# Hybrid HGRN and S5 token mixer with gated convolutional feed-forward

A Trainium2 kernel in Tile, and a series of changes to it. Each change is traced through the code, then its result is given.

The kernel normalises 1040 tokens and projects them with weights split into high and low float32r parts, three matmuls per product. A head loop runs projection steps from `main_steps` and, between them, turns of the generators `hgrn_mix` (chunked gated linear attention) and `s5_half` (state-space halves), whose results go to the DRAM tiles `yb_d` and `y_d`. Output projections then form `ht`, and the feed-forward part walks `GROUPS` of hidden blocks, summing the down-projection in PSUM and folding it into `ht`. TensorE multiplies and transposes, ScalarE evacuates and applies functions, VectorE and Pool do elementwise work, and most DMAs are issued from Sync. Tile derives the semaphores from tile accesses and gives each tag a fixed number of slots.

## The inputs

The reference program's inputs, by name, type and shape:

~~~text
x: float32 [1, 1024, 1024]
meta_tokens: float32 [16, 1024]
mix_norm_g: float32 [1, 1024]
w_in: float32 [1, 1024, 7168]
ssm_lambda_re: float32 [1, 64, 64]
ssm_lambda_im: float32 [1, 64, 64]
ssm_log_dt: float32 [1, 64]
ssm_b_re: float32 [1, 64, 64, 16]
ssm_b_im: float32 [1, 64, 64, 16]
ssm_c_re: float32 [1, 64, 16, 64]
ssm_c_im: float32 [1, 64, 16, 64]
ssm_d: float32 [1, 1024]
ssm_w_glu: float32 [1, 1024, 1024]
w_ssm_proj: float32 [1, 1024, 1024]
hgrn_lb_logits: float32 [2, 1024]
hgrn_norm_g: float32 [1, 128]
w_hgrn_proj: float32 [1, 1024, 1024]
w_out: float32 [1, 1024, 1024]
ffn_norm_g: float32 [1, 1024]
w_up: float32 [1, 1024, 5632]
conv_w: float32 [1, 3, 5632]
conv_b: float32 [1, 5632]
w_down: float32 [1, 2816, 1024]
final_norm_g: float32 [1024]
~~~

## The kernel

This version passes the check below. Parts that the changes do not touch are left out, as marked.

~~~python
import math
from contextlib import ExitStack
import concourse.bass as bass
import concourse.tile as tile
from concourse import mybir
from concourse.masks import make_identity
from concourse._compat import with_exitstack
F32 = mybir.dt.float32
F32R = mybir.dt.float32r
I32 = mybir.dt.int32
U8 = mybir.dt.uint8
BF16 = mybir.dt.bfloat16
AF = mybir.ActivationFunctionType
ALU = mybir.AluOpType
MUL, ADD, SUB, MAX, MIN = ALU.mult, ALU.add, ALU.subtract, ALU.max, ALU.min
DRAM = bass.MemoryType.DRAM
PSUM = bass.MemoryType.PSUM
P = 128
D = 1024
NK = D // P
NM = 16
NT = D + NM
T0 = 14
N1 = NT - T0
FF = 2816
NF = FF // P
EPS = 1e-6
TC = 8
NC = NT // TC
NTL = [(0, 344), (344, 344), (688, 352)]
N1L = [(0, 342), (342, 342), (684, 342)]
HB = 528
NJ0 = 4
NHH = 12
KN = 640
NGATE = (3, 1, 1, 1, 1, 1, 1, 1, 6)
NWARM = 9
MAGIC = 12582912.0
LOG2E = 1.4426950408889634
LN2H = 0.693145751953125
LN2L = 1.42860682030941723212e-6
PI2A = 6.28125
# ... lines 43 to 48 left out
):
    nc = tc.nc
    WQ = nc.sync
    V, S, G, PE, SY = nc.vector, nc.scalar, nc.gpsimd, nc.tensor, nc.sync
    def tt(e, o, a, b, op):
        e.tensor_tensor(out=o, in0=a, in1=b, op=op)
    def ts(e, o, a, s1, op0, s2=None, op1=None):
        if op1 is None:
            e.tensor_scalar(out=o, in0=a, scalar1=s1, scalar2=None, op0=op0)
        else:
            e.tensor_scalar(out=o, in0=a, scalar1=s1, scalar2=s2, op0=op0, op1=op1)
    def stt(e, o, a, s, b, op0, op1):
        e.scalar_tensor_tensor(out=o, in0=a, scalar=s, in1=b, op0=op0, op1=op1)
    def act(o, i, f, **kw):
        S.activation(out=o, in_=i, func=f, **kw)
    def scan(o, a, b, init, op0, op1):
        V.tensor_tensor_scan(out=o, data0=a, data1=b, initial=init, op0=op0, op1=op1)
    def bc(ap, ax, shape):
        return ap.unsqueeze(ax).to_broadcast(shape)
    const = ctx.enter_context(tc.tile_pool(name="const", bufs=1))
    wpool = ctx.enter_context(tc.tile_pool(name="wpool", bufs=2))
    psums = [tc.alloc_tile_pool(name="psum1", bufs=1, space=PSUM)]
    dram = ctx.enter_context(tc.tile_pool(name="dram", bufs=1, space=DRAM))
    def cst(shape, name, dt=F32):
        return const.tile(shape, dt, name=name)
    def pj():
        return psums[-1].tile([P, 512], F32, tag="pj", name="pj", bufs=7 if len(psums) == 1 else 3)
    def sm():
        return psums[-1].tile([P, 512], F32, tag="sm", name="sm", bufs=1 if len(psums) == 1 else 5)
    phase1 = ExitStack()
    phase1.enter_context(tc.manual_schedule())
    ident = cst([P, P], "ident")
    make_identity(nc, ident)
    ones1 = cst([P, 1], "ones1")
    G.memset(ones1, 1.0)
    g1s, g2s = cst([P, NK], "g1s"), cst([P, NK], "g2s")
    SY.dma_start(g1s, g1)
    def rsqrt(y, v, t, h):
        ts(V, y.bitcast(I32), v.bitcast(I32), 1, ALU.logical_shift_right)
        ts(V, y.bitcast(I32), y.bitcast(I32), -1.0, MUL, float(0x5F3759DF), ADD)
        ts(V, h, v, -0.5, MUL)
        for _ in range(3):
            tt(V, t, y, y, MUL)
            tt(V, t, t, h, MUL)
            stt(V, y, t, 1.5, y, ADD, MUL)
    def token_rstd(acc, n, dst, pool):
        nt = (n + P - 1) // P
        last = n - (nt - 1) * P
        ps = sm()
        for i in range(nt):
            m = min(P, n - P * i)
            for j, a in enumerate(acc):
                PE.matmul(
                    ps[:m, i : i + 1], a[:, P * i : P * i + m], ones1, start=(j == 0), stop=(j == len(acc) - 1)
                )
        v, y, t, h = (pool.tile([P, 9], F32, name=f"tr{j}_{n}", tag=f"tr{j}") for j in range(4))
# ... lines 105 to 120 left out
    def step(g, n=1):
        for _ in range(n):
            next(g, None)
    def load_raw(src):
        raw = wpool.tile([P, NK, P], F32, tag="wr", name="wr")
        WQ.dma_start(raw, src)
        return raw
    def load_w(src):
        return split_w(load_raw(src))
    def split_w(raw):
        hi = wpool.tile([P, NK, P], F32R, tag="wh", name="wh")
        lo = wpool.tile([P, NK, P], F32R, tag="wl", name="wl")
        S.copy(out=hi, in_=raw)
        tt(V, lo, raw, hi.bitcast(F32), SUB)
        return hi, lo
    def proj_tile(hl, ah, al, off, s, l):
        hi, lo = hl
        ps = pj()
        n = 0
        for k in range(NK):
            for w, x in ((hi, ah), (hi, al), (lo, ah)):
                PE.matmul(
                    ps[:, :l], w[:, k, :], x[:, k, off + s : off + s + l], start=(n == 0), stop=(n == 3 * NK - 1)
                )
                n += 1
        return ps[:, :l]
    def proj_steps(src, ah, al, off, tiles, evac):
        hl = load_w(src)
        for s, l in tiles:
            evac(proj_tile(hl, ah, al, off, s, l), s, l)
            yield
    def proj(*a):
        for _ in proj_steps(*a):
            pass
    slot_a = tc.alloc_tile_pool(name="slot_a", bufs=1, side="right")
    ah = slot_a.tile([P, NK, NT], F32R, name="ah")
    al = slot_a.tile([P, NK, NT], F32R, name="al")
    u_d = [dram.tile([P, TC, NC], F32, name=f"u_d{b}") for b in range(NK)]
    y_d = [dram.tile([P, TC, NC - 1], F32, name=f"y_d{b}") for b in range(NK)]
    yb_d = [dram.tile([P, N1], F32, name=f"yb_d{b}") for b in range(NK)]
    ga_d = [dram.tile([P, N1], F32, name=f"ga_d{b}") for b in range(2 * NK)]
    t_d = [dram.tile([P, 32, NC], F32, name=f"t_d{i}") for i in range(3)]
    ap_d = dram.tile([TC, 2, 64, 64], F32, name="ap_d")
    s5c = tc.alloc_tile_pool(name="s5c", bufs=1)
    XK = s5c.tile([P, 64, 9], F32, name="XK")
    YK = s5c.tile([P, 64, 9], F32, name="YK")
    X2 = s5c.tile([P, 64], F32, name="X2")
    Y2 = s5c.tile([P, 64], F32, name="Y2")
    r8 = s5c.tile([P, 64], F32, name="r8")
    mV = s5c.tile([P, HB], BF16, name="mV")
    mC = s5c.tile([P, HB], BF16, name="mC")
    mE = s5c.tile([P, HB], BF16, name="mE")
    cmask = s5c.tile([P, P], U8, name="cmask")
    lbs = s5c.tile([P, 2, NK], F32, name="lbs")
    c0 = s5c.tile([P, NK], F32, name="c0")
    c1 = s5c.tile([P, NK], F32, name="c1")
    hgh = s5c.tile([P, 1], F32, name="hgh")
    dds = s5c.tile([16, 64], F32, name="dds")
    p1 = tc.alloc_tile_pool(name="p1", bufs=1, side="right")
    p0 = tc.alloc_tile_pool(name="p0", bufs=1)
    accs = [p0.tile([P, NT], F32, name=f"acc{i}") for i in range(2)]
    rstd = p0.tile([P, NT], F32, name="rstd")
    def masks():
# ... lines 184 to 189 left out
        G.memset(mC[:, 0:1], 1.0)
        G.memset(mC[:, 16:528].rearrange("p (a b) -> p a b", b=128)[:, :, 0:1], 1.0)
        G.memset(mE[:, 16:528].rearrange("p (a b) -> p a b", b=128)[:, :, 127:128], 1.0)
        G.memset(mE[:, 15:16], 1.0)
        cmf = p1.tile([P, P], F32, name="cmf")
        G.memset(cmf, 1.0)
        for r in range(4):
            R = slice(32 * r, 32 * r + 32)
            G.affine_select(
                out=cmf[R, 0:32], in_=cmf[R, 0:32], pattern=[[1, 32]], compare_op=ALU.is_ge, fill=0.0, base=0,
                channel_multiplier=-1,
            )
        V.tensor_copy(out=cmask, in_=cmf)
    def small_consts():
        SY.dma_start(lbs, lbl)
        SY.dma_start(hgh, hgn)
        SY.dma_start(dds, dd)
        yield
        ts(V, hgh, hgh, 0.5, MUL)
        df = p1.tile([P, NK], F32, name="lbdf")
        tt(V, df, lbs[:, 0, :], lbs[:, 1, :], SUB)
        act(df, df, AF.Tanh, scale=0.5)
        ts(V, df, df, 0.5, MUL, 0.5, ADD)
        ts(V, c0, df, 0.5, MUL, 0.5, ADD)
        ts(V, c1, df, -0.5, MUL, 0.5, ADD)
    def cmul(e, orr, oi, ar, ai, br, bi, t1, t2):
        tt(e, t1, ar, br, MUL)
        tt(e, t2, ai, bi, MUL)
        tt(e, orr, t1, t2, SUB)
        tt(e, t1, ar, bi, MUL)
        tt(e, t2, ai, br, MUL)
        tt(e, oi, t1, t2, ADD)
    def s5_params():
        W = 160
        def pt(name):
            return p1.tile([P, W], F32, name=name)
        EP = p1.tile([P, 8, 2, 32], F32, name="EP")
# ... lines 227 to 232 left out
        def exp_(o, x):
            ts(V, x, x, -87.0, MAX, 88.0, MIN)
            ts(V, n, x, LOG2E, MUL, MAGIC, ADD)
            ts(V, n, n, -MAGIC, ADD)
            stt(V, r, n, -LN2H, x, MUL, ADD)
            stt(V, r, n, -LN2L, r, MUL, ADD)
            cs = [1.0 / math.factorial(i) for i in range(8)]
            ts(V, q, r, cs[7], MUL)
            for i in range(6, 0, -1):
                stt(V, q, q, cs[i], r, ADD, MUL)
            ts(V, q, q, 1.0, ADD)
            ts(V, r.bitcast(I32), n, 127.0, ADD, 8388608.0, MUL)
# ... lines 245 to 254 left out
        for c in (PI2A, PI2B, PI2C):
            stt(V, th, n, -c, th, MUL, ADD)
        ts(V, th, th, 0.5, MUL)
        h2, sn, cs = pt("h2"), pt("sn"), pt("cs")
# ... lines 259 to 262 left out
        for i in range(5, 0, -1):
            stt(V, sn, sn, sc[i], h2, ADD, MUL)
        stt(V, sn, sn, 1.0, th, ADD, MUL)
        yield
        ts(V, cs, h2, cc[7], MUL)
        for i in range(6, 0, -1):
            stt(V, cs, cs, cc[i], h2, ADD, MUL)
        ts(V, cs, cs, 1.0, ADD)
        stt(V, q, sn, 2.0, cs, MUL, MUL)
# ... lines 272 to 278 left out
        for i in range(10):
            c, s = e[-1]
            if i < 2:
                nx = p1.tile([P, 2, 32], F32, name=f"ex{i}")
# ... lines 283 to 301 left out
        pw = p1.tile([P, 2, 9, W], F32, name="pw")
        t1 = p1.tile([P, 4, W], F32, name="pt1")
        t2 = p1.tile([P, 4, W], F32, name="pt2")
# ... lines 305 to 333 left out
        LO, HI = slice(0, 64), slice(64, 128)
# ... lines 335 to 347 left out
        apw = p1.tile([64, 2, TC, 64], F32, name="apw")
# ... lines 349 to 355 left out
    def s5_tables(EP, a, e):
        tC = tb.tile([P, 16, NC], F32, name=f"tC{a}")
        tS = tb.tile([P, 16, NC], F32, name=f"tS{a}")
        t1 = tb.tile([P, 16, 32], F32, name=f"t1{a}")
        t2 = tb.tile([P, 16, 32], F32, name=f"t2{a}")
# ... lines 361 to 384 left out
    def by_j(t):
        return t.rearrange("p (c j) -> p c j", j=TC)
    uts = [p1.tile([P, TC, NC], F32, tag="ut", name="ut", bufs=3) for _ in range(2)]
    def part(ut, s, l):
        return ut.rearrange("p j c -> p c j")[:, s // TC : (s + l) // TC, :]
# ... lines 390 to 394 left out
    def w3(pool, n):
        return [pool.tile([P, NK, P], d, tag=t, name=t, bufs=n) for t, d in (("wr", F32), ("wh", F32R), ("wl", F32R))]
    def banks():
        return [pj() for _ in NTL]
    w01 = [w3(p0, 1), w3(wpool, 2)]
    pss = [banks(), banks()]
    xrs = [p0.tile([P, NT], F32, name=f"xr{k}") for k in range(NK)]
    def chunk(w3_, pst, k):
        raw, hi, lo = w3_
        for n, (w, x) in enumerate(((hi, ah), (lo, ah), (hi, al))):
            for ps, (s, l) in zip(pst, NTL):
                PE.matmul(
                    ps[:, :l], w[:, k, :], x[:, k, s : s + l], start=(k == 0 and n == 0), stop=(k == NK - 1 and n == 2)
                )
    def b01(i, k):
        chunk(w01[i], pss[i], k)
    def evac_u(ut, pst):
        for ps, (s, l) in zip(pst, NTL):
            S.copy(out=part(ut, s, l), in_=by_j(ps[:, :l]))
    def split_into(w3_):
        raw, hi, lo = w3_
        S.copy(out=hi, in_=raw)
        tt(V, lo, raw, hi.bitcast(F32), SUB)
    def square(k):
        on_pool = k in (0, 2, 4)
        a = accs[0 if on_pool else 1]
        d = a if k < 2 else p0.tile([P, NT], F32, tag="sq", name="sq", bufs=2)
        if on_pool:
            tt(G, d, xrs[k], xrs[k], MUL)
        else:
            act(d, xrs[k], AF.Square)
        if k > 1:
            tt(G if on_pool else V, a, a, d, ADD)
    def x_cols(k):
        return NTL if k < 2 else [(0, NT)]
# ... lines 430 to 470 left out
    def scale_out(i):
        u0 = uts[i].rearrange("p j c -> p c j")
        tt(V, u0, u0, by_j(rstd), MUL)
        SY.dma_start(u_d[i], uts[i])
    def renorm(k):
        S.copy(out=ah[:, k, :], in_=xrs[k])
        tt(V, al[:, k, :], xrs[k], ah[:, k, :].bitcast(F32), SUB)
# ... lines 478 to 491 left out
    for i in (2, 3):
        uts.append(p1.tile([P, TC, NC], F32, tag="ut", name="ut", bufs=3))
# ... lines 494 to 499 left out
    def u_tile(b, ut, s, l):
        S.copy(out=part(ut, s, l), in_=by_j(proj_tile(hl, ah, al, 0, s, l)))
    hpa = tc.alloc_tile_pool(name="hpa", bufs=1, reuse_waits="tile")
    tb = tc.alloc_tile_pool(name="tb", bufs=1, side="right")
    step(consts)
    for b in range(4, NK):
        if b > 4:
            hl = load_w(wi[b])
        ut = p1.tile([P, TC, NC], F32, tag="ut", name="ut", bufs=3)
# ... lines 509 to 515 left out
    def full(h, name):
        return hps[h % 2].tile([P, NT + 1], F32, tag="hf", name=name, bufs=4)
    def half(name):
        return hps[1].tile([P, HB], F32, tag="hh", name=name, bufs=NHH)
    def ev_copy(dst):
        def f(ps, s, l):
            S.copy(out=dst[:, s : s + l], in_=ps)
        return f
    def ev_tanh(dst):
        def f(ps, s, l):
            act(dst[:, s : s + l], ps, AF.Tanh, scale=0.5)
        return f
    def hgrn_proj_in(h, st):
        vT, f, q, gt = (full(h, n) for n in ("vT", "f", "q", "gt"))
        st.extend((q, f, vT, gt))
        def ev_silu(ps, s, l):
            th = hpa.tile([P, 342], F32, tag="hs", name="th", bufs=3)
            act(th, ps, AF.Tanh, scale=0.5)
            S.copy(out=gt[:, s : s + l], in_=ps)
            stt(V, gt[:, s : s + l], th, 1.0, gt[:, s : s + l], ADD, MUL)
        yield from proj_steps(wi[24 + h], ah, al, 0, NTL, ev_copy(vT))
        yield from proj_steps(wi[16 + h], ah, al, 0, NTL, ev_tanh(f))
        G.memset(f[:, NT : NT + 1], 0.0)
        act(f[:, 0:NT], f[:, 0:NT], AF.Identity, scale=c1[:, h : h + 1], bias=c0[:, h : h + 1])
        yield from proj_steps(wi[8 + h], ah, al, T0, N1L, ev_copy(q))
        yield from proj_steps(wi[32 + h], ah, al, T0, N1L, ev_silu)
    def chunks(ap):
        return ap.rearrange("p (n b) -> p n b", n=4)
    def o_norm(po, n, m, gt, cols, carry_o0=None):
        ss = hps[1].tile([P, 4], F32, tag="n0", name="ss", bufs=2)
        junk = half("junk")
        for i in range(n):
            act(junk[:m, 0:P], po[:m, i * P : (i + 1) * P], AF.Square, accum_out=ss[:m, i : i + 1])
        y, t, hh = (hps[1].tile([P, 4], F32, tag=f"n{j}", name=f"n{j}", bufs=2) for j in (1, 2, 3))
        ts(V, ss[:m, :n], ss[:m, :n], 1.0 / P, MUL, EPS, ADD)
        rsqrt(y[:m, :n], ss[:m, :n], t[:m, :n], hh[:m, :n])
        on = half("on")
        tt(
            V, on[:m, : n * P].rearrange("p (n b) -> p n b", n=n), po[:m, : n * P].rearrange("p (n b) -> p n b", n=n),
            bc(y[:m, :n], 2, [m, n, P]), MUL,
        )
        def fin():
            pb = sm()
            for i in range(n):
                PE.transpose(pb[:, i * m : (i + 1) * m], on[:m, i * P : (i + 1) * P], ident[:m, :m])
            g = gt[:, cols : cols + n * m]
            stt(V, g, pb[:, : n * m], hgh, g, MUL, MUL)
        return fin
    def hgrn_mix(h, hh, carry, q, f, vT, gt):
        if True:
# ... lines 566 to 580 left out
            W4 = Wp[:, 16:528].rearrange("p (a b) -> p a b", b=32)
            Rt, Qb, ko = half("R"), half("Qb"), half("ko")
            R4 = Rt[:, 0:512].rearrange("p (a b) -> p a b", b=32)
            Q4 = Qb[:, 0:512].rearrange("p (a b) -> p a b", b=32)
            V.reciprocal(out=R4[:, :, 0:16], in_=W4[:, :, 0:16])
            V.reciprocal(out=R4[:, :, 16:32], in_=V4[:, :, 16:32])
            K6 = Kb[:, 0 : 4 * KN].rearrange("p (n i w) -> p n i w", n=4, w=160)
            def by32(ap):
                return ap.rearrange("p (n i w) -> p n i w", n=4, w=32)
            tt(V, K6[:, :, :, 0:32], by32(k[:, 0:512]), by32(Wp[:, 0:512]), MUL)
            K4 = Kb[:, 16 : 16 + 4 * KN].rearrange("p (n e) -> p n e", n=4)
            V3 = chunks(Vp[:, 16:528])
            for i in (1, 2, 3):
                w = 32 * i - 16
# ... lines 595 to 597 left out
                )
            ko3 = chunks(ko[:, 0:512])
            tt(
                V, ko3[:, :, 0:112], K4[:, :, 384 : 384 + 112], V3[:, :, 127:128].to_broadcast([P, 4, 112]), MUL,
            )
            tt(V, ko3[:, :, 112:128], chunks(k[:, 16:528])[:, :, 112:128], chunks(Wp[:, 16:528])[:, :, 112:128], MUL)
            yield
            tt(V, K6[:, :, :, 32:48], by32(k[:, 16:528])[:, :, :, 16:32], by32(Rt[:, 0:512])[:, :, :, 16:32], MUL)
            tt(V, Q4[:, :, 0:16], q4[:, :, 0:16], R4[:, :, 0:16], MUL)
            tt(V, Q4[:, :, 16:32], q4[:, :, 16:32], V4[:, :, 16:32], MUL)
            pk = sm()
            nn = 4 if hh == 0 else 3
            for n in range(nn):
                PE.transpose(pk[:, n * P : (n + 1) * P], ko[:, n * P : (n + 1) * P], ident)
            kot = half("kot")
            S.copy(out=kot[:, : nn * P], in_=pk[:, : nn * P])
            if hh == 0:
                m0 = hps[1].tile([P, 4], F32, tag="m0", name="m0", bufs=1)
                V.reciprocal(out=m0[:, 0:2], in_=Wp[:, 14:16])
                tt(V, m0[:, 2:4], m0[:, 0:2], q[:, 0:2], MUL)
                p0 = sm()
                PE.transpose(p0[:16, 0:P], vT[:, 0:16], ident)
                PE.transpose(p0[:16, P : 2 * P], Kb[:, 0:16], ident)
                PE.matmul(p0[:16, 2 * P : 2 * P + 2], Kb[:, 0:16], m0[:, 2:4], start=True, stop=True)
                vk0 = hps[1].tile([16, 2 * P], F32, tag="vk0", name="vk0", bufs=1)
                S.copy(out=vk0, in_=p0[:16, 0 : 2 * P])
                s0 = hps[1].tile([16, 2], F32, tag="s0", name="s0", bufs=1)
                tt(V, s0, p0[:16, 2 * P : 2 * P + 2], m16, MUL)
                po0 = sm()
                PE.matmul(po0[:, P : 2 * P], vk0[:, P : 2 * P], vk0[:, 0:P], start=True, stop=True)
                PE.matmul(po0[:2, 0:P], s0, vk0[:, 0:P], start=True, stop=True)
            yield
            pp = sm()
            for n in range(nn):
                PE.matmul(
                    pp[:, n * P : (n + 1) * P], kot[:, n * P : (n + 1) * P], vtok[:, n * P : (n + 1) * P], start=True,
                    stop=True,
                )
            St = half("St")
            if hh == 0:
                S.copy(out=St[:, 0:P], in_=po0[:, P : 2 * P])
                o_norm(po0, 1, 2, gt, 0)()
            else:
                V.tensor_copy(out=St[:, 0:P], in_=carry)
            for n in range(nn):
                dst = carry if n == 3 else St[:, (n + 1) * P : (n + 2) * P]
                x = 16 + n * P + 127
                stt(V, dst, St[:, n * P : (n + 1) * P], Cp[:, x : x + 1], pp[:, n * P : (n + 1) * P], MUL, ADD)
            tt(V, Cp[:, 16:528], Cp[:, 16:528], q[:, x0 + 2 : x0 + 514], MUL)
            psc = sm()
            for n in range(4):
                for i in range(4):
                    e = 16 + KN * n + 128 * i
                    m = 32 * (i + 1)
                    PE.matmul(
                        psc[:m, n * P + 32 * i : n * P + 32 * i + 32], Kb[:, e : e + m],
                        Qb[:, n * P + 32 * i : n * P + 32 * i + 32], start=True, stop=True,
                    )
            sT = sTs[hh]
            for r in range(4):
                R = slice(32 * r, 32 * r + 32)
                w = P - 32 * r
                V.copy_predicated(
                    out=sT[R, :, 32 * r : P], mask=bc(cmask[R, 0:w], 1, [32, 4, w]),
                    data=psc[R, :].rearrange("p (n b) -> p n b", n=4)[:, :, 32 * r : P],
                )
            yield
            po = sm()
            for n in range(4):
                c = slice(n * P, (n + 1) * P)
                PE.matmul(po[:, c], sT[:, n, :], vtok[:, c], start=True, stop=False)
                PE.matmul(po[:, c], Cp[:, 16 + n * P : 16 + (n + 1) * P], St[:, c], start=False, stop=True)
            fin = o_norm(po, 4, P, gt, 2 + x0)
            yield
            fin()
        if hh == 1:
            SY.dma_start(yb_d[h], gt[:, 0:N1])
    def s5_half(hb):
        b, gs = hb // 2, hb % 2
        g0 = 8 * b + 4 * gs
        c0_ = 64 * gs
        Ct = sp.tile([P, 4, NC], F32, tag="ct", name="Ct")
        St = sp.tile([P, 4, NC], F32, tag="st", name="St")
        rows = slice(64 * gs, 64 * gs + 64)
        for dst, i, r in ((Ct, 0, 0), (Ct, 0, 64), (St, 1, 0), (St, 2, 64)):
            SY.dma_start(dst[r : r + 64], t_d[i][rows, 4 * b : 4 * b + 4, :])
        U = sp.tile([P, 4, NC], F32, tag="run", name="U", bufs=4)
        for g in range(4):
            SY.dma_start(U[:, g, :], u_d[b][c0_ + 16 * g : c0_ + 16 * g + 16].rearrange("h j c -> j h c"))
        Av = sp.tile([P, 2, 256], F32, tag="pt", name="Av", bufs=3)
        Bv = sp.tile([P, 2, 256], F32, tag="pt", name="Bv", bufs=3)
# ... lines 689 to 696 left out
        W = sp.tile([P, 4, 2, 64], F32, tag="w", name="W")
        t1 = sp.tile([P, 4, 64], F32, tag="ptmp", name="t1", bufs=2)
        t2 = sp.tile([P, 4, 64], F32, tag="ptmp", name="t2", bufs=2)
        A = [Av[:, ri, :].rearrange("p (g x) -> p g x", g=4) for ri in range(2)]
        B = [Bv[:, ri, :].rearrange("p (g x) -> p g x", g=4) for ri in range(2)]
        cmul(V, W[:, :, 0, :], W[:, :, 1, :], A[0], A[1], B[0], B[1], t1, t2)
        bl = sp.tile([P, 2, 4, 16], F32, tag="bl", name="bl")
        cl = sp.tile([P, 2, 4, 16], F32, tag="cl", name="cl")
        SY.dma_start(bl, bp[:, :, g0 : g0 + 4, :])
        SY.dma_start(cl, cp[:, :, g0 : g0 + 4, :])
        Vk = sp.tile([P, 4, 9, 16], F32, tag="vk", name="Vk")
        vt = sp.tile([P, 4, 9, 16], F32, tag="pt", name="vt", bufs=3)
        gg = slice(g0, g0 + 4)
        sh = [P, 4, 9, 16]
        tt(V, Vk, cl[:, 0].unsqueeze(2).to_broadcast(sh), XK[:, gg, :].unsqueeze(3).to_broadcast(sh), MUL)
# ... lines 712 to 717 left out
        yield
        pk = sm()
        for g in range(4):
            PE.matmul(
                pk[:16, g * P : (g + 1) * P], bl[:, 0, g, :], Vk[:, g, 0:8, :].rearrange("p k h -> p (k h)"), start=True,
                stop=True,
            )
        kt = sp.tile([16, 4, P], F32, tag="pt", name="kt", bufs=3)
        S.copy(out=kt, in_=pk[:16, :].rearrange("p (g x) -> p g x", g=4))
        di = sp.tile([16, 4, 16], F32, tag="di", name="di")
        tt(V, di, bc(ident[:16, :16], 1, [16, 4, 16]), dds[:, g0 : g0 + 4].unsqueeze(2).to_broadcast([16, 4, 16]), MUL)
        tt(V, kt[:, :, 0:16], kt[:, :, 0:16], di, ADD)
        KT = KTs[0]
# ... lines 731 to 733 left out
        w = sp.tile([P, 4, NC], F32, tag="run", name="w", bufs=4)
        for a in range(2):
            pw_ = sm()
            for g in (2 * a, 2 * a + 1):
                PE.matmul(
                    pw_[:, (g - 2 * a) * NC : (g - 2 * a + 1) * NC], W[:, g].rearrange("p r x -> p (r x)"), U[:, g, :],
                    start=True, stop=True,
                )
            S.copy(out=w[:, 2 * a : 2 * a + 2, :], in_=pw_[:, : 2 * NC].rearrange("p (g c) -> p g c", g=2))
        x = sp.tile([P, 4, NC], F32, tag="run", name="x", bufs=4)
        def swap(o, i):
            SY.dma_start(o[0:64], i[64:128])
            SY.dma_start(o[64:128], i[0:64])
        ws = sp.tile([P, 4, NC], F32, tag="run", name="ws", bufs=4)
# ... lines 748 to 760 left out
        yo = sp.tile([P, 4, NC - 1], F32, tag="yo", name="yo")
        for a in range(2):
            py = sm()
            for g in (2 * a, 2 * a + 1):
                o = py[:, (g - 2 * a) * (NC - 1) : (g - 2 * a + 1) * (NC - 1)]
                PE.matmul(o, KT[:, g, :], U[:, g, 1:NC], start=True, stop=False)
                PE.matmul(
                    o, Vk[:, g, 1:9, :].rearrange("p k h -> p (k h)"), w[:, g, 0 : NC - 1], start=False, stop=True
                )
            act(
# ... lines 771 to 776 left out
    G.memset(m16, 1.0)
    G.affine_select(
        out=m16, in_=m16, pattern=[[1, 2]], compare_op=ALU.is_ge, fill=0.0, base=T0, channel_multiplier=-1
    )
    def ga_steps(m):
        def ev(ps, s, l):
            g = hpa.tile([P, 342], F32, tag="hs", name="ga", bufs=3)
            act(g, ps, AF.Tanh, scale=0.5)
            SY.dma_start(ga_d[m][:, s : s + l], g)
        yield from proj_steps(wi[40 + m], ah, al, T0, N1L, ev)
    gates = iter(range(2 * NK))
    def gate_steps(n):
        for _ in range(n):
            yield from ga_steps(next(gates))
    def main_steps(h, st):
        if h < NK:
            yield from hgrn_proj_in(h, st)
        yield from gate_steps(NGATE[h])
    MIX0 = {0: 1, 1: 1, 2: 1, 3: 1, 5: 1, 6: 1}
    MIX1 = {4: 1, 5: 1, 7: 1, 8: 1, 10: 1, 11: 1}
    S5A = {0: 1, 2: 1, 3: 1, 4: 1, 5: 1, 6: 1}
    S5B = {8: 1, 9: 1, 10: 1, 11: 1, 12: 1, 13: 1}
    prev = []
    for _ in main_steps(0, prev):
        step(params)
        step(tabs[1])
    step(params, 99)
    step(tabs[1], 99)
# ... lines 805 to 808 left out
    psums.append(tc.alloc_tile_pool(name="psum2", bufs=1, space=PSUM, reuse_waits="tile"))
    sp = tc.alloc_tile_pool(name="sp", bufs=1, reuse_waits="tile")
    hp = tc.alloc_tile_pool(name="hp", bufs=1, reuse_waits="tile")
    hps.append(hp)
    Kb = hp.tile([P, 16 + 4 * KN], F32, name="Kb")
    sTs = [hp.tile([P, 4, P], F32, name=f"sT{i}") for i in range(2)]
    KTs = [sp.tile([P, 4, P], F32, name=f"KT{i}") for i in range(1)]
    for t in sTs + KTs:
        G.memset(t, 0.0)
    for h in range(1, NK + 1):
        st = []
        carry = hp.tile([P, P], F32, tag="carry", name="carry", bufs=2)
        fill = [
            (hgrn_mix(h - 1, 0, carry, *prev), MIX0), (hgrn_mix(h - 1, 1, carry, *prev), MIX1),
            (s5_half(2 * h - 2), S5A), (s5_half(2 * h - 1), S5B),
        ]
        for u, _ in enumerate(main_steps(h, st)):
            for g, when in fill:
                step(g, when.get(u, 0))
        for g, _ in fill:
            step(g, 99)
        prev = st
    hp.release()
# ... lines 832 to 834 left out
    t3 = tc.alloc_tile_pool(name="t3", reuse_waits="tile", bufs=4, side="right")
    slot_b = tc.alloc_tile_pool(name="slot_b", reuse_waits="tile", bufs=1)
    bh = slot_b.tile([P, NK, N1], F32R, name="bh")
    bl_ = slot_b.tile([P, NK, N1], F32R, name="bl_")
    slot_c = tc.alloc_tile_pool(name="slot_c", reuse_waits="tile", bufs=1)
    mc = slot_c.tile([P, NK, N1], F32, name="mc")
    def tmp(name):
        return t3.tile([P, TC * (NC - 1)], F32, tag="t3", name=name)
    for m in range(NK):
        SY.dma_start(mc[:, m, :], ga_d[NK + m])
        yr = tmp("yr")
        SY.dma_start(yr[:, 0:N1], yb_d[m])
        S.copy(out=bh[:, m, :], in_=yr[:, 0:N1])
        tt(V, bl_[:, m, :], yr[:, 0:N1], bh[:, m, :].bitcast(F32), SUB)
    def ynat(t):
        v = t.rearrange("p (t c) -> p c t", t=TC)
        return [(slice(0, 2), v[:, 0, 6:8]), (slice(2, N1), v[:, 1 : NC - 1, :])]
    def nat(ap, sl):
        a = ap[:, sl]
        return a if sl.start == 0 else a.rearrange("p (c t) -> p c t", t=TC)
    for m in range(NK):
        def ev_hp(ps, s, l, m=m):
            stt(V, mc[:, m, s : s + l], mc[:, m, s : s + l], 1.0, ps, ADD, MUL)
        proj(whgrn[m], bh, bl_, 0, N1L, ev_hp)
        yr = tmp("yr")
        SY.dma_start(yr, y_d[m].rearrange("p t c -> p (t c)"))
        for sl, v in ynat(yr):
            S.copy(out=nat(ah[:, m, 0:N1], sl), in_=v)
            tt(V, nat(al[:, m, 0:N1], sl), v, nat(ah[:, m, 0:N1], sl).bitcast(F32), SUB)
    for m in range(NK):
        th = tmp("th")
        yr = tmp("yr")
        SY.dma_start(yr, y_d[m].rearrange("p t c -> p (t c)"))
        def ev_glu(ps, s, l, th=th):
            act(th[:, s : s + l], ps, AF.Tanh, scale=0.5)
        proj(wglu[m], ah, al, 0, N1L, ev_glu)
        for sl, v in ynat(yr):
            stt(V, nat(th, slice(sl.start, sl.stop)), nat(th, sl), 1.0, v, ADD, MUL)
        act(bh[:, m, :], th[:, 0:N1], AF.Copy, scale=0.5)
        stt(V, bl_[:, m, :], th[:, 0:N1], 0.5, bh[:, m, :].bitcast(F32), MUL, SUB)
    for m in range(NK):
        ga = tmp("ga")
        SY.dma_start(ga[:, 0:N1], ga_d[m])
        def ev_sp(ps, s, l, ga=ga):
            stt(V, ga[:, s : s + l], ga[:, s : s + l], 1.0, ps, ADD, MUL)
        proj(wssm[m], bh, bl_, 0, N1L, ev_sp)
        tt(G, ga[:, 0:N1], ga[:, 0:N1], mc[:, m, :], ADD)
        act(ah[:, m, 0:N1], ga[:, 0:N1], AF.Copy, scale=0.5)
        stt(V, al[:, m, 0:N1], ga[:, 0:N1], 0.5, ah[:, m, 0:N1].bitcast(F32), MUL, SUB)
    slot_c.release()
    slot_h = tc.alloc_tile_pool(name="slot_h", reuse_waits="tile", bufs=1)
    ht = slot_h.tile([P, NK, D], F32, name="ht")
    rs2 = slot_h.tile([P, N1], F32, name="rs2")
    SY.dma_start(g2s, g2)
    acc = rs2
    for m in range(NK):
        xr = tmp("xr")
        SY.dma_start(xr[:, 0:N1], xt[m * P : (m + 1) * P, T0:NT])
        def ev_o(ps, s, l, xr=xr):
            tt(V, xr[:, s : s + l], xr[:, s : s + l], ps, ADD)
        proj(wout[m], ah, al, 0, N1L, ev_o)
        act(bh[:, m, :], xr[:, 0:N1], AF.Copy, scale=g2s[:, m : m + 1])
        stt(V, bl_[:, m, :], xr[:, 0:N1], g2s[:, m : m + 1], bh[:, m, :].bitcast(F32), MUL, SUB)
        if m == 0:
            act(acc, xr[:, 0:N1], AF.Square)
        else:
            sq = tmp("sq")
            act(sq[:, 0:N1], xr[:, 0:N1], AF.Square)
            tt(V if m > 5 else G, acc, acc, sq[:, 0:N1], ADD)
        for a in range(2):
            pt_ = sm()
            for i in range(4):
                c = 2 + (4 * a + i) * P
                PE.transpose(pt_[:, i * P : (i + 1) * P], xr[:, c : c + P], ident)
            S.copy(
                out=ht[:, 4 * a : 4 * a + 4, m * P : (m + 1) * P], in_=pt_.rearrange("p (n b) -> p n b", n=4)
            )
    step(token_rstd([acc], N1, rs2, t3), 99)
    t3.release()
    slot_a.release()
    fp = tc.alloc_tile_pool(name="fp", reuse_waits="tile", bufs=1, side="right")
    cws = fp.tile([P, 3, 2 * NF], F32, name="cws")
    cbs = fp.tile([P, 2 * NF], F32, name="cbs")
    epst = fp.tile([P, 1], F32, name="epst")
    G.memset(epst, EPS)
    gfb = fp.tile([P, D], F32, name="gfb")
# ... lines 921 to 923 left out
    def up(j, cuts=(slice(0, D),)):
        pre = fp.tile([P, N1], F32, tag="pre", name="pre", bufs=2)
        def ev_up(ps, s, l):
            tt(V, pre[:, s : s + l], ps, rs2[:, s : s + l], MUL)
# ... lines 928 to 930 left out
        u = fp.tile([P, D], F32, tag="u", name="u", bufs=4)
        for c in cuts:
            p = [pre[:, c.start + i : c.stop + i] for i in range(3)]
            act(u[:, c], p[2], AF.Identity, scale=cws[:, 2, j : j + 1], bias=cbs[:, j : j + 1])
            stt(V, u[:, c], p[1], cws[:, 1, j : j + 1], u[:, c], MUL, ADD)
            stt(V, u[:, c], p[0], cws[:, 0, j : j + 1], u[:, c], MUL, ADD)
        return u
    GROUPS = [(0,)] + [(j, j + 1) for j in range(1, NF - 3, 2)] + [(NF - 3, NF - 2, NF - 1)]
    HALVES = (slice(0, D // 2), slice(D // 2, D))
    def final(blocks):
        n = len(blocks)
        ss, y, t, v = (fp.tile([P, 2], F32, tag=f"f{q}", name=f"f{q}", bufs=4) for q in range(4))
        for q, i in enumerate(blocks):
            jk = fp.tile([P, N1], F32, tag="pre", name="jk", bufs=2)
# ... lines 945 to 959 left out
        for q, i in enumerate(blocks):
            o = fp.tile([P, D], F32, tag="u", name="o", bufs=4)
            rows = out[i * P : (i + 1) * P, :]
            for c in (slice(0, D),) if i < NK - 1 else HALVES:
                stt(V, o[:, c], ht[:, i, c], y[:, q : q + 1], gfb[:, c], MUL, MUL)
                SY.dma_start(rows[:, c], o[:, c])
            yield
    for js_ in GROUPS:
        last = js_[-1] == NF - 1
        acts, wds = [], []
        for j in js_:
            u1 = up(j)
            th = fp.tile([P, D], F32, tag="u", name="th", bufs=4)
            act(th, u1, AF.Tanh, scale=0.5)
            stt(V, u1, th, 1.0, u1, ADD, MUL)
            cuts = HALVES if j == NF - 1 else (slice(0, D),)
            u2 = up(NF + j, cuts)
            xh = fp.tile([P, D], F32R, tag="xh", name="xh", bufs=3)
            xl = fp.tile([P, D], F32R, tag="xl", name="xl", bufs=3)
            for c in cuts:
                tt(G if j < NF - 1 else V, u2[:, c], u1[:, c], u2[:, c], MUL)
                act(xh[:, c], u2[:, c], AF.Copy, scale=0.5)
                stt(V, xl[:, c], u2[:, c], 0.5, xh[:, c].bitcast(F32), MUL, SUB)
            acts.append((xh, xl))
            wr = fp.tile([P, D], F32, tag="dr", name="dr", bufs=1)
            WQ.dma_start(wr, wdn[j])
            wh = fp.tile([P, D], F32R, tag="dh", name="dh", bufs=3)
            wl = fp.tile([P, D], F32R, tag="dl", name="dl", bufs=3)
            S.copy(out=wh, in_=wr)
            tt(V, wl, wr, wh.bitcast(F32), SUB)
            wds.append((wh, wl))
        def down(i, hf, ps, js):
            c = slice(512 * hf, 512 * hf + 512)
            for j in js:
                (xh, xl), (wh, wl) = acts[j], wds[j]
                for n, (a, w) in enumerate(((xh, wh), (xh, wl), (xl, wh))):
                    PE.matmul(
                        ps, a[:, i * P : (i + 1) * P], w[:, c], start=(j == 0 and n == 0),
                        stop=(j == len(acts) - 1 and n == 2),
                    )
        def fold(i, hf, ps):
            c = slice(512 * hf, 512 * hf + 512)
            tt(V, ht[:, i, c], ht[:, i, c], ps, ADD)
        if not last:
            for i in range(NK):
                for hf in range(2):
                    ps = sm()
                    down(i, hf, ps, range(len(acts)))
                    fold(i, hf, ps)
        else:
            with tc.manual_schedule():
                fins = []
                pss = {}
                def open_(i):
                    for hf in range(2):
                        pss[i, hf] = pj() if len(pss) % 8 > 4 else sm()
                        down(i, hf, pss[i, hf], (0, 1))
                for i in range(NJ0):
                    open_(i)
                for i in range(NK):
                    if i >= NJ0:
                        open_(i)
                    for hf in range(2):
# ... lines 1023 to 1031 left out
                step(fins[-1])
    fp.release()
    slot_h.release()
    slot_b.release()
# ... lines 1036 to 1038 left out
    def wt(w):
        k, n = w.shape
        return np.ascontiguousarray(w.reshape(k // 128, 128, n // 128, 128).transpose(2, 1, 0, 3))
    def col(v):
        return np.ascontiguousarray(v.reshape(-1, 128).T)
# ... lines 1044 to 1060 left out
    def stack(l):
        l2 = np.concatenate([l.T, l.T], axis=0)
        l1 = np.concatenate([l, l], axis=0)
        l3 = l.reshape(8, 2, 4, 64).transpose(1, 3, 0, 2).reshape(128, 32)
        return np.ascontiguousarray(np.concatenate([l2, l1, l3], axis=1))
# ... lines 1066 to 1069 left out
    def dup(r, m):
        s = np.stack([r, m], axis=1)
        return np.ascontiguousarray(np.concatenate([s, s], axis=0))
# ... lines 1073 to 1076 left out
def kernel(**inputs):
# ... lines 1078 to 1084 left out
    for name, a in _layout(inputs).items():
        arrays[f"in_{name}_dram"] = a
        args.append(nc.dram_tensor(f"in_{name}_dram", a.shape, _mybir.dt.from_np(a.dtype), kind="ExternalInput").ap())
    args.append(nc.dram_tensor("out_0_dram", (D, D), F32, kind="ExternalOutput").ap())
# ... lines 1089 to 1093 left out
~~~

## The check

Each version is built for the chip and then run in the instruction-level simulator with its race detector on. The run must end, and the outputs must be finite and agree with the reference within bounds. A version can fail by a data race (a PSUM bank conflict among them), a semaphore race, a deadlock, NaN or inf, wrong values, a read of memory that it has not written, or a refusal by the build. The simulator fills memory that was never written with NaN and refuses most reads of bytes that still belong to an earlier tile. Tile gives a tile its slot at its first write; tiles of one tag take their slots in the order in which the code first writes them, while other ready work may be reordered; a deadlock over slots is found when the kernel is built.

## Change 1, to the kernel above

~~~diff
--- before.py
+++ after.py
@@ -813,7 +813,7 @@
     Kb = hp.tile([P, 16 + 4 * KN], F32, name="Kb")
     sTs = [hp.tile([P, 4, P], F32, name=f"sT{i}") for i in range(2)]
     KTs = [sp.tile([P, 4, P], F32, name=f"KT{i}") for i in range(1)]
-    for t in sTs + KTs:
+    for t in [Kb] + sTs + KTs:
         G.memset(t, 0.0)
     for h in range(1, NK + 1):
         st = []
~~~

The list of tiles that Pool zeroes once before the head loop gains `Kb`, the key buffer that `hgrn_mix` fills for every head. Two things are to be checked: whether `G.memset` on `Kb` can wait for its bytes without any earlier accessor of them waiting behind it on Pool, and whether every `hgrn_mix` write to `Kb` is ordered after that memset.

`Kb` comes from `hp`, the pool that also holds `sTs`, and is the only tile of its tag. The memset loop stands after `step(params, 99)` and `step(tabs[1], 99)`, so every accessor of a tile that owned these bytes earlier precedes it in the code. The release of such a tile depends on its accessors, and the memset depends on the release. Tile therefore places each accessor ahead of the memset, and none can sit behind it in Pool's strict FIFO. The wait ends.

`hgrn_mix` is a generator. Its body first runs through `step(g, when.get(u, 0))` inside `for h in range(1, NK + 1)`, after the memset in the code. Its writes, such as `tt(V, K6[:, :, :, 0:32], ...)`, fall inside the 16 + 4 * 640 = 2576 columns that Pool zeroes, so Tile records write after write and makes VectorE wait on Pool's semaphore. The Trainium skill's GPSIMD Engine Reference says completion needs all eight cores' writes landed. The memset runs once, so no head's keys are erased.

Verdict: it passes the check.

Result: the version passed the check.

## Change 2, to the kernel above

~~~diff
--- before.py
+++ after.py
@@ -30,7 +30,8 @@
 NTL = [(0, 344), (344, 344), (688, 352)]
 N1L = [(0, 342), (342, 342), (684, 342)]
 HB = 528
-NJ0 = 4
+NPO = (0, 2, 4, 5)
+NJ0 = 2
 NHH = 12
 KN = 640
 NGATE = (3, 1, 1, 1, 1, 1, 1, 1, 6)
~~~

`NJ0`, the number of row blocks whose down-projection sums are opened ahead in the last group, drops from 4 to 2, and a tuple `NPO` is defined. Two things are to be checked: whether every `sm()` or `pj()` bank that `open_` takes is freed by a fold already issued, and whether the tail code using `NJ0` finds each `pss[i, hf]` opened before use.

`open_` picks a bank by `pj() if len(pss) % 8 > 4 else sm()`: lengths 0 to 4 take the five `sm` slots, 5 to 7 the three `pj` slots, each tile one 2 KiB bank. With `NJ0` = 2, four sums open ahead, all in `sm`. Block 2 takes the fifth `sm` and one `pj`, block 3 the other two `pj`. The first eight openings thus use eight different slots. The ninth, `pss[4, 0]`, is the first to want a used one, and by then iterations 0 to 3 of the manually scheduled loop have passed, as they have at the ninth opening of the version it starts from. Banks of earlier groups were emptied by `fold`, `ev_up` or `ev_copy`.

Blocks 0 and 1 are opened by `for i in range(NJ0):`. Blocks 2 to 7 are opened by `if i >= NJ0:` at the head of their own iteration, ahead of `for hf in range(2):`. All sixteen keys exist before use, each once. `start` belongs to entry 0 and `stop` to entry `len(acts) - 1` = 2, whatever `NJ0` is, and no two open sums share a bank. No printed line reads `NPO`.

Verdict: it passes the check.

Result: the version passed the check.

## Change 3, on top of change 1

~~~diff
--- before.py
+++ after.py
@@ -33,7 +33,8 @@
 NJ0 = 4
 NHH = 12
 KN = 640
-NGATE = (3, 1, 1, 1, 1, 1, 1, 1, 6)
+NGATE = (3, 1, 1, 1, 1, 1, 1, 0, 7)
+NS5 = (2, 2, 2, 3, 3, 2, 2, 0)
 NWARM = 9
 MAGIC = 12582912.0
 LOG2E = 1.4426950408889634
@@ -193,12 +194,9 @@
         G.memset(mE[:, 15:16], 1.0)
         cmf = p1.tile([P, P], F32, name="cmf")
         G.memset(cmf, 1.0)
-        for r in range(4):
-            R = slice(32 * r, 32 * r + 32)
-            G.affine_select(
-                out=cmf[R, 0:32], in_=cmf[R, 0:32], pattern=[[1, 32]], compare_op=ALU.is_ge, fill=0.0, base=0,
-                channel_multiplier=-1,
-            )
+        G.affine_select(
+            out=cmf, in_=cmf, pattern=[[-1, P]], compare_op=ALU.is_ge, fill=0.0, base=0, channel_multiplier=1
+        )
         V.tensor_copy(out=cmask, in_=cmf)
     def small_consts():
         SY.dma_start(lbs, lbl)
@@ -648,19 +646,19 @@
             for n in range(4):
                 for i in range(4):
                     e = 16 + KN * n + 128 * i
-                    m = 32 * (i + 1)
+                    q0 = n * P + 32 * i
                     PE.matmul(
-                        psc[:m, n * P + 32 * i : n * P + 32 * i + 32], Kb[:, e : e + m],
-                        Qb[:, n * P + 32 * i : n * P + 32 * i + 32], start=True, stop=True,
+                        psc[32 * i : 32 * i + 32, n * P : (n + 1) * P], Qb[:, q0 : q0 + 32], Kb[:, e : e + P],
+                        start=True, stop=True,
                     )
-            sT = sTs[hh]
-            for r in range(4):
-                R = slice(32 * r, 32 * r + 32)
-                w = P - 32 * r
-                V.copy_predicated(
-                    out=sT[R, :, 32 * r : P], mask=bc(cmask[R, 0:w], 1, [32, 4, w]),
-                    data=psc[R, :].rearrange("p (n b) -> p n b", n=4)[:, :, 32 * r : P],
-                )
+            sS = sTs[hh]
+            V.copy_predicated(out=sS, mask=bc(cmask, 1, [P, 4, P]), data=chunks(psc))
+            yield
+            pT = sm()
+            for n in range(4):
+                PE.transpose(pT[:, n * P : (n + 1) * P], sS[:, n, :], ident)
+            sT = Rt[:, 0:512].rearrange("p (n b) -> p n b", n=4)
+            S.copy(out=sT, in_=chunks(pT))
             yield
             po = sm()
             for n in range(4):
@@ -670,8 +668,8 @@
             fin = o_norm(po, 4, P, gt, 2 + x0)
             yield
             fin()
-        if hh == 1:
-            SY.dma_start(yb_d[h], gt[:, 0:N1])
+            e = slice(514 * hh, 514 + 512 * hh)
+            SY.dma_start(yb_d[h][:, e], gt[:, e])
     def s5_half(hb):
         b, gs = hb // 2, hb % 2
         g0 = 8 * b + 4 * gs
@@ -792,8 +790,8 @@
         if h < NK:
             yield from hgrn_proj_in(h, st)
         yield from gate_steps(NGATE[h])
-    MIX0 = {0: 1, 1: 1, 2: 1, 3: 1, 5: 1, 6: 1}
-    MIX1 = {4: 1, 5: 1, 7: 1, 8: 1, 10: 1, 11: 1}
+    MIX0 = {0: 1, 1: 1, 2: 1, 3: 1, 4: 1, 5: 1, 6: 1}
+    MIX1 = {4: 1, 5: 1, 7: 1, 8: 1, 9: 1, 10: 1, 11: 1}
     S5A = {0: 1, 2: 1, 3: 1, 4: 1, 5: 1, 6: 1}
     S5B = {8: 1, 9: 1, 10: 1, 11: 1, 12: 1, 13: 1}
     prev = []
@@ -841,7 +839,6 @@
     def tmp(name):
         return t3.tile([P, TC * (NC - 1)], F32, tag="t3", name=name)
     for m in range(NK):
-        SY.dma_start(mc[:, m, :], ga_d[NK + m])
         yr = tmp("yr")
         SY.dma_start(yr[:, 0:N1], yb_d[m])
         S.copy(out=bh[:, m, :], in_=yr[:, 0:N1])
@@ -853,8 +850,10 @@
         a = ap[:, sl]
         return a if sl.start == 0 else a.rearrange("p (c t) -> p c t", t=TC)
     for m in range(NK):
-        def ev_hp(ps, s, l, m=m):
-            stt(V, mc[:, m, s : s + l], mc[:, m, s : s + l], 1.0, ps, ADD, MUL)
+        gb = tmp("gb")
+        SY.dma_start(gb[:, 0:N1], ga_d[NK + m])
+        def ev_hp(ps, s, l, m=m, gb=gb):
+            stt(V, mc[:, m, s : s + l], gb[:, s : s + l], 1.0, ps, ADD, MUL)
         proj(whgrn[m], bh, bl_, 0, N1L, ev_hp)
         yr = tmp("yr")
         SY.dma_start(yr, y_d[m].rearrange("p t c -> p (t c)"))
~~~

Scores are computed query-major with a full triangular mask, then transposed into `Rt`; `yb_d` is stored by halves, and gate rows pass through `gb` instead of preloading `mc`. Two things are to be checked: whether `cmask` selects exactly the causal columns of each `psc` row, and whether `Rt` can hold its `hh` slot until the `po` matmuls without blocking tiles those matmuls need.

The score matmul has `Qb[:, q0 : q0 + 32]` as stationary operand and writes `psc[32 * i : 32 * i + 32, ...]`, so a row p is a query and the 128 columns are keys of the block. `pattern=[[-1, P]]` with `channel_multiplier=1` keeps ones where p - c >= 0, so `cmask` marks exactly the keys c <= p. A row in band i reaches at most column 32i + 31, inside the 32(i + 1) columns that the version it starts from read from `Kb`; later columns were at least zeroed by the memset. Unselected entries of `sS` keep their zero, and the transpose restores the key-major operand for `po`.

`Rt` is read by the `po` matmuls beside `vtok`, `Cp` and `St`. All of these are first written before `psc` is masked, so the matmuls need no further `hh` slot. A later tile waiting for `Rt` waits only for them. `junk` and `on` come after.

The stores cover columns 0 to 514 and 514 to 1026. Three slices of 342 fill all 1026 columns of `mc` from `gb` before Pool reads them.

Verdict: it passes the check.

Result: the version passed the check.

## Change 4, to the kernel above

~~~diff
--- before.py
+++ after.py
@@ -193,12 +193,9 @@
         G.memset(mE[:, 15:16], 1.0)
         cmf = p1.tile([P, P], F32, name="cmf")
         G.memset(cmf, 1.0)
-        for r in range(4):
-            R = slice(32 * r, 32 * r + 32)
-            G.affine_select(
-                out=cmf[R, 0:32], in_=cmf[R, 0:32], pattern=[[1, 32]], compare_op=ALU.is_ge, fill=0.0, base=0,
-                channel_multiplier=-1,
-            )
+        G.affine_select(
+            out=cmf, in_=cmf, pattern=[[-1, P]], compare_op=ALU.is_ge, fill=0.0, base=0, channel_multiplier=1
+        )
         V.tensor_copy(out=cmask, in_=cmf)
     def small_consts():
         SY.dma_start(lbs, lbl)
~~~

The four banded `affine_select` calls that shape `cmf` become one call over the whole square, with the signs of the column step and channel multiplier exchanged. Two things are to be checked: whether `cmask[R, 0:w]` still marks, for each 32-row band, the entries that `copy_predicated` must take from `psc`, and whether the entries of `sT` left unselected are the ones that must stay zero.

In this kernel `psc` is key-major: `Kb[:, e : e + m]` is the stationary operand, so partitions are keys and columns are queries. For band r, `copy_predicated` pairs key 32r + a with query 32r + c through `cmask[R, 0:w]`, and causality asks for c >= a. The four banded calls set that triangle in columns 0 to 31 and left ones beyond.

The new call keeps ones where p - c >= 0 with p = 32r + a, that is c <= 32r + a. In band 0 this selects c <= a, the opposite triangle: key 0 is copied for query 0 alone, where all 128 queries need it. In band 3, `w` is 32 and every c up to 31 passes, so pairs with c < a, a query earlier than its key, are copied too.

`sT` was zeroed once by `G.memset(t, 0.0)` and the mask never changes. The needed entries of band 0, queries a + 1 to 127, stay zero for every head. The selected ones are written scores, so everything is finite. `po` sums future keys and loses past ones, `yb_d` carries the error on, and the output values are wrong.

Verdict: it gives wrong values.

Result: the version gave wrong values.

~~~text
output 0 (1, 1024, 1024): relative error 1.374e+00 (under 2e-2 is asked for); farthest at (0, 797, 244): 43.0084114074707 for -19.36579704284668
~~~

## Change 5, on top of change 3

~~~diff
--- before.py
+++ after.py
@@ -792,8 +792,11 @@
         yield from gate_steps(NGATE[h])
     MIX0 = {0: 1, 1: 1, 2: 1, 3: 1, 4: 1, 5: 1, 6: 1}
     MIX1 = {4: 1, 5: 1, 7: 1, 8: 1, 9: 1, 10: 1, 11: 1}
-    S5A = {0: 1, 2: 1, 3: 1, 4: 1, 5: 1, 6: 1}
-    S5B = {8: 1, 9: 1, 10: 1, 11: 1, 12: 1, 13: 1}
+    S5P = {
+        2: ({0: 1, 2: 1, 3: 1, 4: 1, 5: 1, 6: 1}, {8: 1, 9: 1, 10: 1, 11: 1, 12: 1, 13: 1}),
+        3: ({0: 1, 1: 1, 2: 1, 3: 1, 4: 2}, {5: 1, 6: 1, 7: 1, 8: 1, 9: 2}, {10: 1, 11: 1, 12: 1, 13: 1, 14: 2}),
+    }
+    halves = iter(range(2 * NK))
     prev = []
     for _ in main_steps(0, prev):
         step(params)
@@ -818,8 +821,8 @@
         carry = hp.tile([P, P], F32, tag="carry", name="carry", bufs=2)
         fill = [
             (hgrn_mix(h - 1, 0, carry, *prev), MIX0), (hgrn_mix(h - 1, 1, carry, *prev), MIX1),
-            (s5_half(2 * h - 2), S5A), (s5_half(2 * h - 1), S5B),
         ]
+        fill += [(s5_half(next(halves)), w) for w in S5P.get(NS5[h - 1], ())]
         for u, _ in enumerate(main_steps(h, st)):
             for g, when in fill:
                 step(g, when.get(u, 0))
@@ -839,6 +842,7 @@
     def tmp(name):
         return t3.tile([P, TC * (NC - 1)], F32, tag="t3", name=name)
     for m in range(NK):
+        SY.dma_start(mc[:, m, :], ga_d[NK + m])
         yr = tmp("yr")
         SY.dma_start(yr[:, 0:N1], yb_d[m])
         S.copy(out=bh[:, m, :], in_=yr[:, 0:N1])
~~~

The `s5_half` generators are dealt from one iterator, two, three or none per head by `NS5` and `S5P`, and the preload of `mc` from `ga_d` returns beside `gb`. Two things are to be checked: whether each `s5_half` finishes before the next takes its `sp` tiles and `KTs[0]`, and whether the `mc` preload is ordered before the `ev_hp` writes to it.

`NS5` adds up to 16 = 2 * `NK`, so `halves` deals every half once; a count of 0 gives the empty tuple. With two generators the six turns are u = 0 and 2 to 6 for one, and 8 to 13 for the other. With three they are 0 to 4, 5 to 9 and 10 to 14, the last u of each counted twice. At h = 4 and 5 `main_steps` yields 12 + 3 = 15 times, so all eighteen turns come. No two halves share a u, and six turns of one, as many as `S5A` gives before `S5B` starts, precede the next one's first. A later half's `U`, `Vk` or `Ct` thus waits only on readers standing earlier in the code. `KTs[0]` is one tile, and Tile orders its rewriting behind the `py` matmuls that read it.

The preload of `mc[:, m, :]` stands in the first `m` loop, and `ev_hp` writes `mc[:, m, s : s + l]` in the next. The bytes overlap, so Tile makes VectorE wait for that DMA's semaphore. Three slices of 342 replace all 1026 columns with values from `gb`, and `tt(G, ga[:, 0:N1], ga[:, 0:N1], mc[:, m, :], ADD)` reads only those.

Verdict: it passes the check.

Result: the version passed the check.

## Change 6, on top of change 3

~~~diff
--- before.py
+++ after.py
@@ -792,8 +792,11 @@
         yield from gate_steps(NGATE[h])
     MIX0 = {0: 1, 1: 1, 2: 1, 3: 1, 4: 1, 5: 1, 6: 1}
     MIX1 = {4: 1, 5: 1, 7: 1, 8: 1, 9: 1, 10: 1, 11: 1}
-    S5A = {0: 1, 2: 1, 3: 1, 4: 1, 5: 1, 6: 1}
-    S5B = {8: 1, 9: 1, 10: 1, 11: 1, 12: 1, 13: 1}
+    S5P = {
+        2: ({0: 1, 2: 1, 3: 1, 4: 1, 5: 1, 6: 1}, {8: 1, 9: 1, 10: 1, 11: 1, 12: 1, 13: 1}),
+        3: ({0: 1, 1: 1, 2: 1, 3: 1, 4: 2}, {5: 1, 6: 1, 7: 1, 8: 1, 9: 2}, {10: 1, 11: 1, 12: 1, 13: 1, 14: 2}),
+    }
+    halves = iter(range(2 * NK))
     prev = []
     for _ in main_steps(0, prev):
         step(params)
@@ -818,8 +821,8 @@
         carry = hp.tile([P, P], F32, tag="carry", name="carry", bufs=2)
         fill = [
             (hgrn_mix(h - 1, 0, carry, *prev), MIX0), (hgrn_mix(h - 1, 1, carry, *prev), MIX1),
-            (s5_half(2 * h - 2), S5A), (s5_half(2 * h - 1), S5B),
         ]
+        fill += [(s5_half(next(halves)), w) for w in S5P.get(NS5[h - 1], ())]
         for u, _ in enumerate(main_steps(h, st)):
             for g, when in fill:
                 step(g, when.get(u, 0))
@@ -980,10 +983,10 @@
                 act(xh[:, c], u2[:, c], AF.Copy, scale=0.5)
                 stt(V, xl[:, c], u2[:, c], 0.5, xh[:, c].bitcast(F32), MUL, SUB)
             acts.append((xh, xl))
-            wr = fp.tile([P, D], F32, tag="dr", name="dr", bufs=1)
+            wr = fp.tile([P, D], F32, tag="dr", name="dr", bufs=2)
             WQ.dma_start(wr, wdn[j])
-            wh = fp.tile([P, D], F32R, tag="dh", name="dh", bufs=3)
-            wl = fp.tile([P, D], F32R, tag="dl", name="dl", bufs=3)
+            wh = fp.tile([P, D], F32R, tag="dh", name="dh", bufs=2)
+            wl = fp.tile([P, D], F32R, tag="dl", name="dl", bufs=2)
             S.copy(out=wh, in_=wr)
             tt(V, wl, wr, wh.bitcast(F32), SUB)
             wds.append((wh, wl))
@@ -993,8 +996,7 @@
                 (xh, xl), (wh, wl) = acts[j], wds[j]
                 for n, (a, w) in enumerate(((xh, wh), (xh, wl), (xl, wh))):
                     PE.matmul(
-                        ps, a[:, i * P : (i + 1) * P], w[:, c], start=(j == 0 and n == 0),
-                        stop=(j == len(acts) - 1 and n == 2),
+                        ps, a[:, i * P : (i + 1) * P], w[:, c], start=(j == 0 and n == 0), stop=(j == 1 and n == 2)
                     )
         def fold(i, hf, ps):
             c = slice(512 * hf, 512 * hf + 512)
~~~

The `s5_half` generators are dealt by `NS5` and `S5P`, the down-projection buffers become two each for `dr`, `dh` and `dl`, and `stop` is tied to `j == 1`. Two things are to be checked: whether two `dh` and `dl` slots hold all weights that each entry of `GROUPS` keeps live, and whether `stop` closes every accumulation exactly at its last matmul.

`NF` is 22, so `GROUPS` ends with (19, 20, 21). For each entry the loop writes `wh` (tag `"dh"`, now two slots) and `wl` and appends them to `wds`; all `down` matmuls follow that loop. The copies for 19 and 20 fill `"dh"`, and the `wh` of 21 waits for one to be released.

Those two are read by `down(i, hf, pss[i, hf], (0, 1))` for all sixteen sums. `open_` runs ahead for four blocks, eight sums, in five `sm` and three `pj` slots: every bank. A ninth sum needs a bank emptied by `fold`, which needs that sum's third term, and the third term reads the `wh` of 21. So 21 waits for 19 and 20, they wait for the later sums, the sums wait for banks, and the banks wait for 21. The build finds this deadlock.

`stop=(j == 1 and n == 2)` also misplaces the end of some sums. Group (0,) never closes its sum before `fold` reads it, and the last group closes before entry 2. The slots stop the kernel at scheduling, before any sum is read. On the chip, the Trainium skill's PSUM page says, `last_mm` has no observable effect.

Verdict: it deadlocks.

Result: the version deadlocked.

~~~text
DeadlockException: Deadlock detected!
Tile dh_17896 (needed by I-17898, InstTensorCopy from kernel.py::990) is waiting for a slot of tag 'dh' (without tag= or offset=, a tile's tag is its name) of pool 'fp' (bufs=2); all of that tag's slots are held by dh_17506, dh_17698.
If the tiles on a line above must be live at the same time, raise bufs= for their tag or give some of them another tag.
  line 1090, in kernel: with _tile.TileContext(nc, schedule_with_timeline_sim=True) as tc:
~~~
